# A change to a kernel

A Trainium2 kernel in raw Bass. Each change is traced through the code before it is run; then its result is given, and at the end why.

## The inputs

From the reference program:

~~~python
D_MODEL = 2048
BATCH = 1
SEQ = 256
DEPTH = 1
D_HGRN = D_MODEL // 2
HGRN_HEAD_DIM = 128
HGRN_HEADS = D_HGRN // HGRN_HEAD_DIM
D_CONV = D_MODEL - D_HGRN
D_MIX = D_HGRN + D_CONV
CONV_WIDTH = 3
CHUNK = 64
D_FF = -(-8 * D_MODEL // (3 * 256)) * 256
EPS = 1e-6
SPLIT_SIZES = (D_HGRN, D_HGRN, D_HGRN, D_HGRN, D_HGRN, D_CONV, D_CONV, D_CONV)
D_IN_PROJ = sum(SPLIT_SIZES)
SPLIT_OFFSETS = [int(o) for o in np.cumsum(SPLIT_SIZES)[:-1]]
N_HEADS_MLA = 8
Q_LORA_RANK = 512
KV_LORA_RANK = 512
QK_NOPE_DIM = 128
QK_ROPE_DIM = 64
QK_HEAD_DIM = QK_NOPE_DIM + QK_ROPE_DIM
V_HEAD_DIM = 128
MLA_WIDTH = N_HEADS_MLA * V_HEAD_DIM
N_HEADS_SB = 8
SB_HEAD_DIM = 128
SB_WIDTH = N_HEADS_SB * SB_HEAD_DIM
D_FF_2 = -(-8 * D_MODEL // (3 * 256)) * 256
D_IN = Q_LORA_RANK + KV_LORA_RANK + QK_ROPE_DIM + 3 * SB_WIDTH + 2 * D_MODEL
Q_BLOCK = 128
ROPE_THETA = 10000.0
_drawn_inputs = setup_inputs
def setup_inputs(seed=0):
    out = dict(first_inputs(seed))
    for name, value in second_inputs(seed + 1).items():
        if name != "x":
            out[name + "_2"] = value
    return out
def setup_inputs(seed=0):
    import zlib
    import numpy as np
    out = dict(_drawn_inputs(seed))
    spreads = {}
    factors = {'hgrn_norm_w': 6.934,
     'ffn_norm_w': 4.356,
     'final_norm_w': 2.677,
     'g_norm1_2': 7.138,
     'g_norm2_2': 4.209,
     'g_q_latent_2': 8.0,
     'g_kv_latent_2': 8.0,
     'g_q_head_2': 8.0,
     'g_k_head_2': 8.0}
    for name, (base, spread) in spreads.items():
        noise = np.random.default_rng([zlib.crc32(name.encode()), seed]).standard_normal(out[name].shape)
        drawn = base * np.exp(spread * noise) if base else spread * noise
        out[name] = __import__('jax').numpy.asarray(drawn.astype(out[name].dtype))
    for name, factor in factors.items():
        out[name] = (out[name] * factor).astype(out[name].dtype)
    return out
~~~

## The kernel

This version passes the check below. Parts that the changes do not touch are left out, as marked.

~~~python
from contextlib import ExitStack
import numpy as np
import concourse.bass as bass
from concourse import mybir
F32 = mybir.dt.float32
F32R = mybir.dt.float32r
U8 = mybir.dt.uint8
ALU = mybir.AluOpType
ACT = mybir.ActivationFunctionType
AX_X = mybir.AxisListType.X
ds = bass.ds
P = 128
S = 256
TT = S // P
D = 2048
KT = D // P
NB = 512
# ... lines 18 to 22 left out
HEADS = DH // P
FF = 5632
FKT = FF // P
GH_HEADS = 2
GROUPS = HEADS // GH_HEADS
GW = GH_HEADS * P
LEVELS = 7
NOPE, ROPE, VD = 128, 64, 128
# ... lines 31 to 36 left out
def level_masks():
    r = np.arange(P)[:, None]
    t = np.arange(P)[None, :]
    masks = [(r // (2 << s) == t // (2 << s)) & (r >> s != t >> s) for s in range(LEVELS)]
# ... lines 41 to 44 left out
    before = (r < t).astype(np.float32)
# ... lines 46 to 62 left out
        self.eng, self.sem, self.n, self.shift = eng, sem, 0, 0
    def done(self, ins):
        ins.then_inc(self.sem, 1)
        self.n += 1
        self.eng.wait_ge(self.sem, self.n + self.shift)
# ... lines 68 to 72 left out
def build_program(nc, a, out):
    V, A, T = nc.vector, nc.scalar, nc.tensor
    with ExitStack() as ctx:
        def sb(name, shape, dt=F32, stack=ctx):
            return stack.enter_context(nc.sbuf_tensor(name, shape, dt))
        def sem(name):
            return ctx.enter_context(nc.semaphore(name))
# ... lines 80 to 85 left out
        with ExitStack() as use:
            h_w = sb("h_w", [P, 4 * 4 * P], stack=use)
# ... lines 88 to 92 left out
        masks = sb("masks", [P, LEVELS * P], U8)
# ... lines 94 to 104 left out
        after = plain[:, P:2 * P]
        ones = plain[:, 2 * P:3 * P]
# ... lines 107 to 147 left out
        with ExitStack() as use:
# ... lines 149 to 151 left out
            h_qT = sb("h_qT", [P, 4 * P], stack=use)
            h_kT = sb("h_kT", [P, 2, 4 * P], stack=use)
            h_a = sb("h_a", [P, 4 * P], stack=use)
            h_c = sb("h_c", [P, 4 * P], stack=use)
# ... lines 156 to 198 left out
        with ExitStack() as use:
            acc = use.enter_context(nc.psum_tensor("acc", [P, 2, TT, NB], F32))
            tp = use.enter_context(nc.psum_tensor("tp", [P, 2, NB], F32))
            aux = use.enter_context(nc.psum_tensor("aux", [P, 2, NB], F32))
# ... lines 203 to 217 left out
        sq_done, var_ready, root_ready, norm_ready = sem("squares_done"), sem("variance_ready"), sem("root_ready"), sem("norm_ready")
        tp_ready, stage_ready, op_ready = sem("transposed"), sem("stage_ready"), sem("operand_ready")
# ... lines 220 to 236 left out
        OG = {}
# ... lines 238 to 241 left out
        def sp_chunk(sp, c, i, per, src, n=NB):
# ... lines 243 to 245 left out
        def act_chunk(act, c, i, per, n=NB):
# ... lines 247 to 250 left out
            A.activation(hi[:, k, :, 0:n], raw[:, k, :, 0:n], ACT.Copy).then_inc(hi_ready, 1)
# ... lines 252 to 256 left out
        def pe_chunk(pe, c, i, per, into, kt, first, last, n=NB, left=(op_hi, op_lo), half=None):
            k = c % RING
            pe.wait_ge(lo_ready, i * per + c + 1)
            for t in range(TT):
                for kk in range(CK):
                    lh, ll = (o[:, kt + kk, t * P:(t + 1) * P] for o in left)
                    dst = into[:, t, 0:n]
# ... lines 264 to 277 left out
        def sp_pairs(sp, name, n, src, also=None):
# ... lines 279 to 314 left out
        def norm_squares_only(act, n, t, src=None, into=None):
            A.activation((xn if into is None else into)[:, t], (x if src is None else src)[:, t], ACT.Square, accum_out=small[:, 0, t:t + 1]).then_inc(sq_done, 1)
            act.wait_ge(sq_done, TT * n + t + 1)
# ... lines 318 to 328 left out
        def norm_begin(dve, cd, n):
            dve.wait_ge(sq_done, TT * (n + 1))
# ... lines 331 to 371 left out
        def pe_operand(pe, g0, n, src, only=None):
            for g in range(n) if only is None else only:
# ... lines 374 to 381 left out
                ins.then_inc(tp_ready, 1)
        def act_operand(act, g0, n, scale, bias=None, only=None):
            for g in range(n) if only is None else only:
                G = g0 + g
                act.wait_ge(tp_ready, G + 1)
# ... lines 387 to 398 left out
        def dve_operand(dve, cd, g0, n, kt0, only=None):
# ... lines 400 to 405 left out
        def pe_fed(pe, op, n, src):
            pe_operand(pe, OG[op], n, src, only=range(min(2, n)))
            def feed(k):
                if 0 < k and k + 1 < n:
                    pe_operand(pe, OG[op], n, src, only=[k + 1])
                if k < n:
                    pe.wait_ge(op_ready, OG[op] + k + 1)
            return feed
        def pe_normed(pe, op, n):
            def operand(g):
# ... lines 416 to 418 left out
                for kk in range(CK):
                    for t in range(TT):
                        c = (CK * g + kk) * P
                        dst = tp[:, G % 2, kk * S + t * P:kk * S + (t + 1) * P]
                        ins = T.transpose(dst, xn[:, t, c:c + P], ident)
                ins.then_inc(tp_ready, 1)
            operand(0)
            operand(1)
            def feed(k):
                if 0 < k < 7:
                    operand(k + 1)
                if k < 8:
                    pe.wait_ge(op_ready, OG[op] + k + 1)
# ... lines 432 to 448 left out
        def dve_ada(dve, cd, n, i, k, ring):
# ... lines 450 to 465 left out
            if k == 7:
                if n in ADA_PLAIN and not later(i):
                    dve.sem_inc(ada_folded)
                else:
                    dve.wait_ge(ada_kept, i + n) if n or later(i) else None
                    cd.done(V.transpose(aux[:, 1], ada_acc[:]))
                    V.tensor_reduce(ada_part[:], aux[:, 1].rearrange("p (b t) -> p b t", t=32), AX_X, ALU.add).then_inc(ada_folded, 1)
# ... lines 473 to 482 left out
        def dve_ada_keep(dve, n, i):
            dve.wait_ge(ada_col, i + n + 1)
            c = ds(i * 4 + 4 * n, 4)
            if n in ADA_PLAIN and not later(i):
                V.tensor_tensor(ada[:, c], aux[:, 1, 0:4], bada[:, c], ALU.add).then_inc(ada_kept, 1)
# ... lines 488 to 493 left out
        def dve_ada_at(dve, cd, n, ring, before=True):
# ... lines 495 to 500 left out
        def pe_ada_at(pe, n, before=True):
# ... lines 502 to 509 left out
        REC = (((4 * DH, ACT.Silu), (DH + NB, ACT.Copy), (2 * DH + NB, ACT.Copy)),
               ((NB, ACT.Silu), (3 * DH + NB, ACT.Copy), (4 * DH + NB, ACT.Silu)),
               ((6 * DH, ACT.Copy), (7 * DH, ACT.Copy), (5 * DH, ACT.Copy)),
               ((6 * DH + NB, ACT.Copy), (7 * DH + NB, ACT.Copy), (5 * DH + NB, ACT.Copy)))
        r0 = small[:, 5, 8:8 + TT]
        def x_piece(sp, j):
            c = slice(j * NB, (j + 1) * NB)
# ... lines 517 to 528 left out
        def sp_in1(sp):
            for c in range(4, 32):
                sp_chunk(sp, CH["in1"] + c, 0, 32, in1_src(c // 8, c % 8))
                if c >= 16 and c - 16 in ADA_AT:
                    if ADA_AT[c - 16] == 0:
                        sp.wait_ge(sq_done, TT)
# ... lines 535 to 548 left out
        def pe_start(pe):
            pe.wait_ge(s_ident, 16)
            pe.wait_ge(s_gain, 16)
            T.transpose(aux[:, 0, 0:16], rows[0:16, 0], ident[0:16, 0:16]).then_inc(s_tr, 1)
        def pe_columns(pe):
            pe.wait_ge(s_const, 11 * 16)
            T.transpose(aux[:, 1, 0:C_END], rows[0:C_END, 0], ident[0:C_END, 0:C_END])
            T.transpose(aux[:, 0, P:P + 96], rows[0:96, 1], ident[0:96, 0:96]).then_inc(s_tr, 1)
# ... lines 557 to 561 left out
        def act_columns(act):
            act.wait_ge(s_tr, 2)
            A.activation(cact[:], aux[:, 1, C_C:C_C + KT], ACT.Silu).then_inc(s_cact, 1)
        def dve_start(dve):
            V.memset(small[:, 4, 0:1], 0.0).then_inc(s_zero, 1)
            dve.wait_ge(s_tr, 1)
            V.tensor_copy(cols[:, 0:16], aux[:, 0, 0:16]).then_inc(s_cols, 1)
        def dve_columns(dve):
            dve.wait_ge(s_tr, 2)
            V.tensor_copy(cols[:, 16:C_END], aux[:, 1, 16:C_END]).then_inc(s_cols, 1)
            V.tensor_copy(bada[:], aux[:, 0, P:P + 96]).then_inc(s_cols, 1)
        def dve_tables(dve):
            dve.wait_ge(s_table, 2 * 16)
            V.tensor_copy(masks[:], masks_in[:]).then_inc(s_cols, 1)
# ... lines 576 to 584 left out
        def act_in1(act):
            for c in range(32):
# ... lines 587 to 589 left out
                if c < 8:
                    act_operand(act, OG["h1"], 8, col(C_ATTN), only=[c])
# ... lines 592 to 611 left out
        def dve_in1(dve, cd):
            for c in range(32):
                if c == 0:
                    dve_chunk(dve, CH["in1"], 0, 32)
                    dve_operand_by_tile(dve, cd, OG["h1"], 0)
                elif c < 8:
                    dve_operand(dve, cd, OG["h1"], 8, 0, only=[c])
# ... lines 619 to 624 left out
                if c == 12:
                    norm_end(dve, cd, 0)
                    cd.done(V.tensor_copy(r0, small[:, 3, 0:TT]))
                    for t in range(TT):
                        dve.sem_inc(norm_ready)
# ... lines 630 to 639 left out
        def pe_in1(pe):
            def operand(g):
                if g == 0:
                    pe.wait_ge(s_first, 16)
                elif g % 2 == 0 or g == 1:
                    pe.wait_ge(s_piece[g // 2], 16)
                pe_operand(pe, OG["h1"], 8, x, only=[g])
            operand(0)
            operand(1)
            for b in range(4):
                if b >= 2:
                    pe.wait_ge(acc_free[b % 2], 1)
                for k in range(8):
                    if b == 0:
                        if 0 < k < 7:
                            operand(k + 1)
                        pe.wait_ge(op_ready, OG["h1"] + k + 1)
# ... lines 657 to 668 stand in the diff
        def two_halves(ap, first, apart, h):
            return strided(ap, first, (apart, 2), (2 * h, 4 * P // (2 * h)), (1, h))
        def two_edges(ap, first, apart, h):
            return strided(ap, first, (apart, 2), (2 * h, 4 * P // (2 * h)), (0, h))
        RC = 24
        def rec_chunk(g, k):
            return CH["in1b"] + RC * g + k
        def sp_rec(sp):
            for g in range(GROUPS):
# ... lines 678 to 682 left out
        def act_rec_gates(act, g):
# ... lines 684 to 687 left out
            else:
                act.wait_ge(h_sem["gates"], g)
            if g == 2:
                act.wait_ge(h_sem["blk"], 3)
            A.activation(h_g[:], zz(g), ACT.Abs).then_inc(h_sem["abs"], 1)
            act.wait_ge(h_sem["abs"], g + 1)
            A.activation(h_g[:], h_g[:], ACT.Exp, scale=-1.0).then_inc(h_sem["exp"], 1)
            act.wait_ge(h_sem["exp"], g + 1)
            A.activation(h_g[:], h_g[:], ACT.Ln, bias=1.0).then_inc(h_sem["ln"], 1)
        def act_rec_keys(act, g):
            act.wait_ge(h_sem["k"], g * 2 + 1)
            A.activation(h_k[:], h_k[:], ACT.Exp, scale=-1.0).then_inc(h_sem["k"], 1)
        def act_rec_readout(act, n):
            c0, func = REC[n // 3][n % 3]
            act.wait_ge(chunk_used, CH["in1b"] + 8 * (n + 1))
# ... lines 703 to 714 stand in the diff
        def act_rec(act):
            for g in range(GROUPS):
                last = g == GROUPS - 1
                for k in range(RC):
                    act_chunk(act, rec_chunk(g, k), 0, 4 * RC)
                    if k == 1:
                        if g:
                            act_rec_readout(act, 3 * g - 1)
                        else:
# ... lines 724 to 731 stand in the diff
                        if k == 16:
                            act_rec_gates(act, g + 1)
                        if k == 19:
                            act_rec_keys(act, g + 1)
                    else:
# ... lines 737 to 741 left out
        def dve_rec_keys(dve, cd, g):
            if g == 0:
                dve.wait_ge(acc_free[0], 2)
            if g == 2:
                dve.wait_ge(h_sem["blk"], 4)
            cd.done(V.tensor_copy(h_q[:], PR(0, g)))
            dve.wait_ge(h_sem["ln"], g + 1)
            for t in range(TT):
                ins = V.scalar_tensor_tensor(out=h_k[:, t], in0=zz(g)[:, t], scalar=0.0, in1=h_g[:, t], op0=ALU.max, op1=ALU.add)
                if t == 0:
                    cd.done(ins)
            ins.then_inc(h_sem["k"], 1)
        def dve_rec_gates(dve, cd, g):
# ... lines 755 to 764 stand in the diff
            tk = h_sq[:].rearrange("p (t n) -> p t n", t=TT)
            cd.done(V.tensor_tensor(tk, h_k[:, :, 0], h_k[:, :, 1], ALU.add))
            cd.done(V.tensor_tensor(tk, tk, h_q[:], ALU.mult))
# ... lines 768 to 782 stand in the diff
            kd, qd = h_kd[:, s % 2], h_qd[:, s % 2]
# ... lines 784 to 798 stand in the diff
            v = PR(3 * DH, g)
            for x4 in range(4):
                t, h = x4 // 2, x4 % 2
                c = slice(x4 * P, (x4 + 1) * P)
                ins = V.scalar_tensor_tensor(out=h_o[:, c], in0=v[:, t, h * P:(h + 1) * P], scalar=diag[:, x4:x4 + 1],
                                             in1=tp[:, 0, c], op0=ALU.mult, op1=ALU.add)
            ins.then_inc(h_sem["copied"], 1)
        def dve_rec_norm(dve, cd, g):
            dve.wait_ge(h_sem["copied"], g + 1)
# ... lines 808 to 812 left out
            V.reciprocal(r, v).then_inc(h_sem["var"], 1)
        def dve_rec_y(dve, cd, g):
            v, y, tmp = (small[:, j, 0:4] for j in (1, 3, 4))
            dve.wait_ge(h_sem["root"], g + 1)
# ... lines 817 to 820 left out
            cd.done(V.tensor_tensor(o_heads, o_heads, y.unsqueeze(2).to_broadcast([P, 4, P]), ALU.mult))
            dve.wait_ge(h_sem["blk"], 1 if g < 2 else 6)
            V.tensor_tensor(PR(4 * DH, g), PR(4 * DH, g), h_o[:].rearrange("p (t n) -> p t n", t=TT), ALU.mult).then_inc(h_sem["y"], 1)
        def dve_rec(dve, cd):
            cd.done(V.memset(h_a[:], 0.0))
            D_AT = {6: 0, 7: 1, 9: 2, 11: 3, 13: 4, 15: 5, 16: 6, 18: 7}
            dve.wait_ge(s_cols, 4)
            for g in range(GROUPS):
                last = g == GROUPS - 1
                for k in range(RC):
# ... lines 831 to 849 stand in the diff
                        if D_AT[k] < LEVELS:
                            dve_widen(dve, cd, D_AT[k])
                    if g < 2 and k in ADA_REC:
                        dve_ada(dve, cd, A_REC + g, 0, ADA_REC[k], ada_ring0)
                    if not last:
# ... lines 855 to 860 left out
                    else:
                        if k == 7:
                            dve_conv_input(dve, 0)
                        if k == 15:
                            dve.wait_ge(h_sem["tr"], 3 * GROUPS)
# ... lines 866 to 870 left out
        def pe_rec(pe):
            pe.wait_ge(s_cols, 4)
            def transposed(g, j):
                if j == 2:
                    pe.wait_ge(h_sem["trq"], g * 3 + 1)
                for x4 in range(4):
                    t, h = x4 // 2, x4 % 2
                    src = (h_q[:, t], h_k[:, t, 0], h_k[:, t, 1])[j]
                    ins = T.transpose(tp[:, j % 2, x4 * P:(x4 + 1) * P], src[:, h * P:(h + 1) * P], ident)
                ins.then_inc(h_sem["tr"], 1)
            def gates_turned(g):
                pe.wait_ge(h_sem["gates"], g + 1)
                pe.wait_ge(h_sem["trq"], g * 3 + 3)
                for d in range(2):
                    for x4 in range(4):
                        t, h = x4 // 2, x4 % 2
# ... lines 887 to 895 stand in the diff
                for x4 in range(4):
                    y4 = x4 if s < LEVELS else (x4 + 2) % 4
                    ins = T.matmul(aux[:, s % 2, x4 * P:(x4 + 1) * P], kd[:, x4 * P:(x4 + 1) * P],
# ... lines 899 to 905 stand in the diff
                    pe.wait_ge(h_sem["blk"], 5)
                if g == GROUPS - 1:
                    pe.wait_ge(cv["y"], 3)
                v = PR(3 * DH, g)
                for x4 in range(4):
                    t, h = x4 // 2, x4 % 2
                    vh = [v[:, tt, h * P:(h + 1) * P] for tt in range(TT)]
                    o = tp[:, 0, x4 * P:(x4 + 1) * P]
                    T.matmul(o, h_a[:, x4 * P:(x4 + 1) * P], vh[t], start=True, stop=False)
                    x4o = (x4 + 2) % 4
                    ins = T.matmul(o, h_c[:, x4o * P:(x4o + 1) * P], vh[1 - t], start=False, stop=True)
                ins.then_inc(h_sem["o"], 1)
            for g in range(GROUPS):
                last = g == GROUPS - 1
                pe.wait_ge(h_sem["k"], g * 2 + 2)
                if g:
                    pe.wait_ge(h_sem["copied"], g)
                transposed(g, 0)
                transposed(g, 1)
                for k in range(RC):
                    if k == 0:
                        if g:
                            pe.wait_ge(h_sem["blk"], 3 * g - 1)
                        else:
                            pe.wait_ge(acc_free[0], 2)
                    if k == 8:
                        pe.wait_ge(h_sem["blk"], 3 * g + 1)
                    if k == 16:
                        if g:
                            pe.wait_ge(h_sem["blk"], 3 * g)
                        else:
                            pe.wait_ge(acc_free[1], 2)
                    pe_chunk(pe, rec_chunk(g, k), 0, 4 * RC, acc[:, k // 16], CK * (k % 8), k % 8 == 0, k % 8 == 7)
# ... lines 939 to 945 stand in the diff
                        gates_turned(g)
                    if 5 <= k <= 19 and k % 2:
                        scores(g, (k - 5) // 2)
                    if last:
# ... lines 950 to 956 left out
        cv = {n: sem("conv_" + n) for n in ("u", "tr", "evac", "y", "zero")}
        yr = proj[:, :, 4 * DH:5 * DH]
        cb, cc, ch = (proj[:, :, j * DH:(j + 1) * DH] for j in (5, 6, 7))
        CV_HALF = HEADS // 2
        def conv_bank(m):
            return (tp if m < CV_HALF else aux)[:, m % 2]
        def pe_conv(pe, m):
# ... lines 964 to 970 stand in the diff
            for j, src in enumerate((cc, cb)):
                for t in range(TT):
                    ins = T.transpose(conv_bank(m)[:, (2 * j + t) * P:(2 * j + t + 1) * P], src[:, t, m * P:(m + 1) * P], ident)
            ins.then_inc(cv["tr"], 1)
        def act_conv(act, m):
            if m == 0:
                act.wait_ge(cv["zero"], 1)
            act.wait_ge(cv["tr"], m + 1)
# ... lines 979 to 981 left out
            A.activation(cv_u[:, m % 2, 1:S + 1], conv_bank(m)[:, 0:S], ACT.Copy).then_inc(cv["evac"], 1)
            A.activation(cv_y[:, m % 2], conv_bank(m)[:, 0:S], ACT.Copy, scale=w).then_inc(cv["evac"], 1)
        def dve_conv_input(dve, half):
            dve.wait_ge(h_sem["blk"], 9 if half == 0 else 11)
            c = slice(half * NB, (half + 1) * NB)
# ... lines 987 to 998 left out
        LEFT = (((op2_hi, op2_lo), 0), ((op2_hi, op2_lo), 2)) + tuple(((op_hi, op_lo), kt) for kt in (0, 2, 4, 6, 12, 14))
        def sp_out1(sp):
            for c in range(32):
                b, k = c // 8, c % 8
# ... lines 1003 to 1009 stand in the diff
            for c in range(32):
                if c == 3:
                    act_rec_readout(act, 3 * GROUPS - 1)
                    act_rec_root(act, GROUPS - 1)
                act_chunk(act, CH["out1"] + c, 0, 32)
                if c == 3:
                    act_operand(act, OG["rec"], 4, scale, only=[0, 1])
                    act_conv(act, 4)
                if c == 4:
                    act_conv(act, 5)
                    act_operand(act, OG["rec"], 4, scale, only=[2])
                if c == 5:
                    act_conv(act, 6)
                    act_operand(act, OG["rec"], 4, scale, only=[3])
                if c == 6:
                    act_conv(act, 7)
        def dve_out1(dve, cd):
            readout = readout_add(dve, "out1")
            for c in range(32):
                dve_chunk(dve, CH["out1"] + c, 0, 32)
                if c == 1:
                    dve_copied(dve, GROUPS - 1)
                    dve_rec_norm(dve, cd, GROUPS - 1)
                if c == 2:
                    dve_operand(dve, cd, OG["rec"], 4, 0, only=[0, 1])
                    dve_rec_y(dve, cd, GROUPS - 1)
                if c == 3:
                    dve_conv(dve, cd, 4)
                if c == 4:
                    dve_operand(dve, cd, OG["rec"], 4, 0, only=[2])
                    dve_conv(dve, cd, 5)
                if c == 5:
                    dve_operand(dve, cd, OG["rec"], 4, 0, only=[3])
# ... lines 1043 to 1049 left out
        def pe_out1(pe, ahead):
            def operand(j):
                pe.wait_ge(h_sem["y"], j + 1)
                pe_operand(pe, OG["rec"], 4, yr, only=[j])
            for c in range(32):
                b, k = c // 8, c % 8
                if k == 0:
                    if b < 2:
                        pe.wait_ge(h_sem["blk"], 3 * GROUPS - 1 + b)
                    else:
                        pe.wait_ge(acc_free[b % 2], BL["out1"] // 2 + 1)
                if b == 0:
                    if k in (0, 1):
                        pe.wait_ge(cv["y"], 2 * k + 2)
                    elif k < 6:
                        pe.wait_ge(op_ready, OG["rec"] + k - 1)
                    else:
                        pe.wait_ge(cv["y"], 2 * k - 6)
                left, kt = LEFT[k]
                pe_chunk(pe, CH["out1"] + c, 0, 32, acc[:, b % 2], kt, k == 0, k == 7, left=left)
                if c == 0:
                    pe.wait_ge(h_sem["copied"], GROUPS)
# ... lines 1072 to 1098 left out
        ff = {1: {n: sem("ff1_" + n) for n in ("g", "a", "tr", "ev", "sp")}, 2: {n: sem("ff2_" + n) for n in ("g", "a", "tr", "ev", "sp")}}
        def sp_gu(sp, n, w):
# ... lines 1101 to 1103 left out
            def pair(i, with_ada):
                for m in range(2):
                    for k in range(8):
                        sp_chunk(sp, CH[f"gu{n}"] + 8 * m + k, i, 16, src(i, m, k))
                        if with_ada:
                            if n == 2 and not later(i) and m == 0 and k == 3:
                                sp.wait_ge(op_ready, OG["merged"] + 8)
# ... lines 1111 to 1123 left out
        def act_turn(act, n, i, part):
            f = ff[n]
            if part == 0:
                act.wait_ge(f["tr"], i + 1)
            for m in range(3 * part, min(3 * part + 3, 16)):
                r, q = divmod(m, 4)
                src = f_g[32 * q:32 * q + 32].rearrange("p t (c r x) -> p r c t x", c=4, r=4)[:, r]
                dst = hid[32 * r:32 * r + 32, ds(i * 4, 4), :].rearrange("p c (t q x) -> p q c t x", t=TT, q=4)[:, q]
                A.activation(dst, src, ACT.Copy).then_inc(f["ev"], 1)
# ... lines 1133 to 1139 left out
        def act_gu(act, n, feed, roots=None):
            name, f = f"gu{n}", ff[n]
            p0 = BL[name] % 2
            def pair(i):
                for m in range(2):
                    for k in range(8):
# ... lines 1146 to 1154 left out
                        if m == 1 and k == (4 if roots and not later(i) else 1):
# ... lines 1156 to 1167 left out
                            act.sem_inc(acc_free[p0])
# ... lines 1169 to 1171 left out
        def dve_product(dve, n, i, roots=None):
# ... lines 1173 to 1176 left out
            if later(i):
                dve.wait_ge(f["tr"], i)
# ... lines 1179 to 1186 left out
            dve.sem_inc(acc_free[p1])
        def dve_turn(dve, n, i):
            V.transpose(f_g[:].rearrange("p t n -> p (t n)"), f_a[:].rearrange("p t n -> p (t n)")).then_inc(ff[n]["tr"], 1)
        def dve_gu(dve, cd, n, feed, roots=None, begun=None):
# ... lines 1191 to 1193 left out
            def pair(i, with_ada):
                if with_ada and not isinstance(i, int):
                    cd.enter(i, 1, 9)
                for m in range(2):
                    for k in range(8):
# ... lines 1199 to 1206 left out
                        if roots and not later(i) and m == 1 and k == 3:
                            norm_end(dve, cd, roots)
                            for t in range(TT):
                                dve.sem_inc(norm_ready)
# ... lines 1211 to 1245 left out
        def pe_row(pe, n, base):
            pe.wait_ge(ada_kept, base // 4 + 4)
            T.transpose(aux[0:KT, 0, 0:P], ada[:, base:base + KT], ident).then_inc(row_turned, 1)
        def dve_row(dve, n):
            dve.wait_ge(row_turned, n + 1)
            V.tensor_copy(gt_row[0:KT, 0:P], aux[0:KT, 0, 0:P]).then_inc(row_kept, 1)
# ... lines 1252 to 1254 left out
        def pool_row_in(pool, n):
            pool.wait_ge(row_out, 16 * n + 16)
            pool.dma_start(gt_row[:], gate_rows[n].unsqueeze(0).to_broadcast([P, D])).then_inc(row_in, 16)
# ... lines 1258 to 1266 left out
        def act_dn(act, n):
            f, c0 = ff[n], CH[f"dn{n}"]
            for j in range(STEPS):
# ... lines 1270 to 1274 left out
                A.activation(f_hi[:, j % 2], hid[:, 2 * kc:2 * kc + 2, :], ACT.Copy).then_inc(f["sp"], 1)
# ... lines 1276 to 1288 left out
        def dve_dn(dve, cd, n, lo_done, readout, roots=None):
# ... lines 1290 to 1324 left out
        def dve_modulation(dve, cd, base, gain, kept):
            dve.wait_ge(ada_kept, kept)
# ... lines 1327 to 1346 left out
        def readout_dn1(dve):
            def f(q, m):
# ... lines 1349 to 1351 left out
                if j < 2:
# ... lines 1353 to 1355 left out
                    dve.sem_inc(acc_free[p])
# ... lines 1357 to 1365 left out
                dve.sem_inc(acc_free[p])
# ... lines 1367 to 1481 left out
        sk = {n: sem("stick_" + n) for n in ("in", "tr", "q", "k", "z", "l", "n", "b", "tail", "w", "e", "a", "o", "op")}
        lt = {n: sem("latent_" + n) for n in ("sq", "var", "root", "ready", "tr", "ev", "split")}
        ml = {n: sem("mla_" + n) for n in ("sq", "sum", "var", "root", "in", "v", "tr", "rt", "qk", "kr", "z", "m", "e", "p", "ptr", "pt", "o", "op", "q", "kp")}
# ... lines 1485 to 1507 left out
        def act_read2(act, n, dst, func):
            done2(act, n)
            A.activation(dst, acc[:, bank2(n)], func).then_inc(acc_free[bank2(n)], 1)
# ... lines 1511 to 1515 left out
        def act_latent_root(act):
            act.wait_ge(lt["var"], 1)
            A.activation(small[:, 3, 0:4], small[:, 2, 0:4], ACT.Sqrt).then_inc(lt["root"], 1)
        def act_latent(act, j):
            act.wait_ge(lt["tr"], j + 1)
            for kk in range(CK):
                m = C_GQL + CK * j + kk
                A.activation(latent(j)[:, kk], tp[:, j % 2, kk * S:(kk + 1) * S], ACT.Copy, scale=cols[:, m:m + 1]).then_inc(lt["ev"], 1)
# ... lines 1524 to 1527 left out
        def act_pe(act):
            act.wait_ge(lt["tr"], LG + 1)
            A.activation(k_pe, tp[:, 0, 0:P].rearrange("p (t n) -> p t n", t=TT), ACT.Copy).then_inc(lt["ev"], 1)
# ... lines 1531 to 1533 left out
        def act_fetch(act, g):
            if g:
                act.wait_ge(ml["tr"], g)
                act.wait_ge(ml["rt"], g)
            else:
                act.wait_ge(ml["q"], 1)
                act.wait_ge(ml["kp"], 1)
                act.wait_ge(ml["root"], 2)
            two = slice(2 * g, 2 * g + 2)
            roots = small[:, 3, 0:32].rearrange("p (d t h) -> p d t h", d=2, t=TT)
            A.activation(m_r[:], roots[:, :, :, two], ACT.Copy).then_inc(ml["in"], 1)
# ... lines 1545 to 1570 left out
        def act_stick(act, g, at):
# ... lines 1572 to 1583 left out
            if at == 8:
                act.wait_ge(sk["z"], g + 1)
                A.activation(s_l[:], aux[:, :, 0:TRI], ACT.Abs).then_inc(sk["l"], 1)
# ... lines 1587 to 1593 left out
            if at == 14:
                act.wait_ge(sk["o"], g + 1)
                A.activation(y_b[:, 2 * g:2 * g + 2, :], aux[:, :, 0:S], ACT.Copy).then_inc(sk["op"], 1)
        def act_second(act):
            h2 = lambda g: act_operand(act, OG["h2"], 8, lambda m: mod[:, m:m + 1], lambda m: ada[:, m:m + 1], only=[g])
            merged = lambda g: act_operand(act, OG["merged"], 8, None, only=[g])
            for G in range(G_END):
# ... lines 1601 to 1605 left out
                if n is not None:
# ... lines 1607 to 1611 left out
                    elif n == 2:
                        done2(act, 2)
                        A.activation(shared[0:ROPE], acc[0:ROPE, bank2(2), 0, 0:S], ACT.Copy).then_inc(acc_free[bank2(2)], 1)
# ... lines 1615 to 1640 left out
                if G == G_SB + 2:
                    act.wait_ge(acc_free[bank2(10)], freed2(10))
                    A.activation(k_sq[:, :, 6:8], kvv[:, :, 6:8, 0:NOPE], ACT.Square).then_inc(ml["sq"], 1)
                    act.wait_ge(ml["var"], 1)
                    A.activation(small[:, 3, 0:32], small[:, 2, 0:32], ACT.Sqrt).then_inc(ml["root"], 1)
# ... lines 1646 to 1708 left out
        def dve_mla(dve, cd, g, at):
            if at == 3:
# ... lines 1711 to 1713 left out
                V.tensor_copy(m_rt[0:ROPE], aux[0:ROPE]).then_inc(ml["kr"], 1)
# ... lines 1715 to 1721 left out
            if at == 6:
                dve.wait_ge(ml["e"], g * 4 + 4)
                cd.done(V.reciprocal(m_st[:, 0], m_st[:, 2]))
                for t, seg in SEGS:
                    n = seg.stop - seg.start
                    V.tensor_tensor(m_s[:, :, seg], m_s[:, :, seg], m_st[:, 0, :, t:t + 1].to_broadcast([P, GH_HEADS, n]), ALU.mult).then_inc(ml["p"], 1)
            if at == 10:
# ... lines 1729 to 1731 left out
                V.tensor_tensor(l, aux[:, :, 0:S], h.bitcast(F32), ALU.subtract).then_inc(ml["op"], 1)
        def dve_stick(dve, cd, g, at):
            if at == 6:
                dve.wait_ge(sk["q"], g + 1)
                V.tensor_copy(s_qk[:, :, S:2 * S], tp[:, :, S:2 * S]).then_inc(sk["k"], 1)
# ... lines 1737 to 1742 left out
            if at == 11:
                dve.wait_ge(sk["b"], g + 1)
                dve.wait_ge(sk["tail"], g + 1)
                V.tensor_tensor(s_b[:], s_b[:], tp[:, :, 0:TRI], ALU.subtract).then_inc(sk["w"], 1)
# ... lines 1747 to 1749 left out
        def dve_second(dve, cd, out_readout):
            merged = lambda g: dve_operand(dve, cd, OG["merged"], 8, 0, only=[g])
            after = dve_second_steps(dve, "in2", xw2)
            for G in range(G_END):
# ... lines 1754 to 1777 left out
                if G == G_UP + 6:
# ... lines 1779 to 1783 left out
                    dve_rope_sums(cd, m_kr[:].unsqueeze(2), 1).then_inc(ml["kp"], 1)
# ... lines 1785 to 1801 left out
                if G == G_SB + 2:
# ... lines 1803 to 1809 left out
                    dve.sem_inc(ml["root"])
# ... lines 1811 to 1818 left out
                if G in (G_PP + 2, G_PP + 3):
                    if G == G_PP + 2:
                        dve.wait_ge(sk["op"], GROUPS)
# ... lines 1822 to 1847 left out
        def pe_latent(pe, j):
            pe.wait_ge(lt["ready"], 2 * (j // 2) + 2)
            if j < 2:
                pe.wait_ge(stage_ready, CK * (OG["h2"] + 8))
# ... lines 1852 to 1856 left out
            ins.then_inc(lt["tr"], 1)
        def pe_key_rope(pe):
# ... lines 1859 to 1862 left out
            ins.then_inc(lt["tr"], 1)
        def pe_mla(pe, g, at):
            if at == 0:
# ... lines 1866 to 1876 left out
                ins.then_inc(ml["tr"], 1)
# ... lines 1878 to 1882 left out
            if at == 2:
                pe.wait_ge(ml["qk"], 2 * g + 2)
                pe.wait_ge(ml["kr"], g + 1)
                for h in range(GH_HEADS):
                    for t, seg in SEGS:
                        dst = aux[:, h, seg]
# ... lines 1889 to 1904 left out
        def pe_stick(pe, g, at):
            if at == 3:
# ... lines 1907 to 1909 left out
                else:
                    pe.wait_ge(ml["pt"], GROUPS)
# ... lines 1912 to 1915 left out
                ins.then_inc(sk["tr"], 1)
            if at == 5:
# ... lines 1918 to 1921 left out
                else:
                    pe.wait_ge(ml["op"], GROUPS)
# ... lines 1924 to 1939 left out
        def pe_merged(pe, g):
# ... lines 1941 to 1948 left out
            ins.then_inc(tp_ready, 1)
        def pe_key_product(pe, c, b):
            pe.wait_ge(lo_ready, c + 1)
            wh, wl = all_tiles(hi, c), all_tiles(lo, c)
            dst = acc[0:ROPE, b % 2, 0, 0:S]
# ... lines 1954 to 1958 left out
        def pe_second(pe, h2):
            n = 0
            for G in range(G_END):
# ... lines 1962 to 1979 left out
                elif G < G_OUT:
                    k = (G - G_PP) % 4
                    if (G - G_PP) % 8 < 4:
                        pe.wait_ge(ml["op"], GROUPS)
                        pe_chunk(pe, c, 0, 4, into, CK * (k % 2), k == 0, k == 3, left=(ya_hi[k // 2], ya_lo[k // 2]))
# ... lines 1985 to 1987 left out
                else:
                    k = (G - G_OUT) % 8
                    if G < G_OUT + 8:
                        pe.wait_ge(op_ready, OG["merged"] + k + 1)
# ... lines 1992 to 2000 left out
                for g in range(GROUPS):
# ... lines 2002 to 2057 left out
        def _(dve):
# ... lines 2059 to 2067 left out
            def readout2(name, q0):
                def f(i, m):
# ... lines 2070 to 2075 left out
                    c = slice(j * NB, (j + 1) * NB)
                    if j < 3:
                        whole()
                    if j == 3:
# ... lines 2080 to 2087 left out
                        dve.sem_inc(acc_free[p])
                        dve.wait_ge(added, q0 + j + TT)
                        return
                    V.tensor_tensor(gt_tmp[:], acc[:, p], gt_row[:, c].unsqueeze(1).to_broadcast([P, TT, NB]), ALU.mult).then_inc(acc_free[p], 1)
# ... lines 2092 to 2099 left out
            def ffn2_feed(k):
                if k == 0:
                    dve_operand_by_tile(dve, cd, OG["ffn2"], 0)
                elif k < 8:
                    dve_operand(dve, cd, OG["ffn2"], 8, 0, only=[k])
# ... lines 2105 to 2119 left out
            pe_gu(pe, 1, ffn1_feed)
            pe_dn(pe, 1, dn_lo[1])
            pe_second(pe, pe_normed(pe, "h2", 1))
            pe_gu(pe, 2, pe_normed(pe, "ffn2", 2))
            pe_dn(pe, 2, dn_lo[2])
# ... lines 2125 to 2130 stand in the diff
            pool.dma_start(m_const[:], a["k_mla"]).then_inc(m_load, 16)
            pool.dma_start(m_pos[:], a["positions_2"][0].rearrange("(t p) -> p t", p=P), allow_slow_non_contiguous=True).then_inc(m_load, 16)
            pool.wait_ge(ada_col, A_GU2)
            pool.dma_start(m_gq[:], a["g_q_head_2"][:, NOPE:QH].to_broadcast([P, ROPE])).then_inc(m_gain, 16)
            pool.dma_start(m_gk[:], a["g_k_head_2"][:, NOPE:QH].to_broadcast([P, ROPE])).then_inc(m_gain, 16)
# ... lines 2136 to 2151 left out
~~~

## The check

Each version is built for the chip and then run in the instruction-level simulator with its race detector on. The run must end, and the outputs must be finite and agree with the reference within bounds. A version can fail by a data race, a semaphore race, a deadlock, NaN or inf, wrong values, a read of memory that it has not written, or a refusal by the build. The simulator fills memory that was never written with NaN and refuses most reads of bytes that still belong to an earlier tile.

## Change 1, to the kernel above

~~~diff
--- before.py
+++ after.py
@@ -657,12 +657,14 @@
                     pe_chunk(pe, CH["in1"] + 8 * b + k, 0, 32, acc[:, b % 2], CK * k, k == 0, k == 7)
                     if b == 0 and k == 3:
                         pe_columns(pe)
-        h_sem = {n: sem("rec_" + n) for n in ("abs", "exp", "ln", "k", "gates", "tr", "trq", "x", "e", "d", "s", "a", "o", "var", "root", "blk", "copied", "alone", "y")}
+        h_sem = {n: sem("rec_" + n) for n in ("abs", "exp", "ln", "k", "gates", "ones", "kept", "tr", "trq", "x", "e", "d", "s", "a", "o", "var", "root", "blk", "copied", "alone", "y")}
         def PR(c0, g):
             return proj[:, :, ds(g * GW + c0, GW)]
         def zz(g):
             return proj[:, :, DH:3 * DH].rearrange("p t (d n) -> p t d n", d=2)[:, :, :, ds(g * GW, GW)]
         ST = LEVELS + 1
+        DVE_KEEPS = 5
+        ACT_KEEPS = ST - DVE_KEEPS
         W_AS, W_AP, W_BS, W_BP = (j * 4 * P for j in range(4))
         def strided(ap, first, *dims):
             return bass.AP(ap.tensor, ap.offset + first, [list(ap.ap[0])] + [list(d) for d in dims])
@@ -703,12 +705,30 @@
             act_scaled(act, c0, acc[:, 1 if n % 3 == 2 else 0], func).then_inc(h_sem["blk"], 1)
         def act_rec_factors(act, g):
             if g:
-                act.wait_ge(h_sem["d"], 3 * ST * g)
+                act.wait_ge(h_sem["d"], 2 * ST * g)
             else:
                 act.wait_ge(tp_ready, OG["h1"] + 8)
             for d, first in ((0, W_AP), (1, W_BS)):
                 act.wait_ge(h_sem["x"], 2 * g + d + 1)
                 A.activation(h_w[:, first:first + 4 * P], tp[:, d], ACT.Exp).then_inc(h_sem["e"], 1)
+        def act_trq(act, g, j):
+            dst = (h_qT[:], h_kT[:, 0], h_kT[:, 1])[j]
+            if g:
+                act.wait_ge(h_sem["d"], 2 * ST * g)
+            act.wait_ge(h_sem["tr"], g * 3 + j + 1)
+            A.activation(dst, tp[:, j % 2], ACT.Copy).then_inc(h_sem["trq"], 1)
+        def act_keep(act, g, s):
+            act.wait_ge(h_sem["s"], g * ST + s + 1)
+            if s == LEVELS:
+                A.activation(h_c[:], aux[:, s % 2], ACT.Copy).then_inc(h_sem["kept"], 1)
+                return
+            h = 1 << s
+            for b in range(P // (2 * h)):
+                for r, c in ((2 * b, 2 * b + 1), (2 * b + 1, 2 * b)):
+                    rows_, cols_ = slice(r * h, (r + 1) * h), slice(c * h, (c + 1) * h)
+                    dst = h_a[rows_].rearrange("p (x n) -> p x n", x=4)[:, :, cols_]
+                    ins = A.activation(dst, aux[rows_, s % 2].rearrange("p (x n) -> p x n", x=4)[:, :, cols_], ACT.Copy)
+            ins.then_inc(h_sem["kept"], 1)
         def act_rec_root(act, g):
             act.wait_ge(h_sem["var"], g + 1)
             A.activation(small[:, 3, 0:4], small[:, 2, 0:4], ACT.Sqrt).then_inc(h_sem["root"], 1)
@@ -724,8 +744,15 @@
                             act_in1_readout(act, 3)
                     if k == 2 and g:
                         act_rec_root(act, g - 1)
+                    if k == 3:
+                        act_trq(act, g, 0)
+                        act_trq(act, g, 1)
+                    if k == 4:
+                        act_trq(act, g, 2)
                     if k == 6:
                         act_rec_factors(act, g)
+                    if k in (19, 21, 23):
+                        act_keep(act, g, DVE_KEEPS + (k - 19) // 2)
                     if k in (9, 17):
                         act_rec_readout(act, 3 * g + (k - 9) // 8)
                     if not last:
@@ -755,10 +782,6 @@
             for t in range(TT):
                 ins = V.scalar_tensor_tensor(out=zz(g)[:, t], in0=zz(g)[:, t], scalar=0.0, in1=h_g[:, t], op0=ALU.min, op1=ALU.subtract)
             ins.then_inc(h_sem["gates"], 1)
-        def dve_trq(dve, g, j):
-            dst = (h_qT[:], h_kT[:, 0], h_kT[:, 1])[j]
-            dve.wait_ge(h_sem["tr"], g * 3 + j + 1)
-            V.tensor_copy(dst, tp[:, j % 2]).then_inc(h_sem["trq"], 1)
         diag = small[:, 5, 16:20]
         def dve_diagonal(dve, cd, g):
             dve.wait_ge(h_sem["k"], g * 2 + 2)
@@ -768,15 +791,14 @@
             cd.done(V.tensor_reduce(diag, h_sq[:].rearrange("p (x n) -> p x n", x=4), AX_X, ALU.add))
         def dve_keep(dve, cd, g, s):
             dve.wait_ge(h_sem["s"], g * ST + s + 1)
-            if s < LEVELS:
-                dve.sem_inc(h_sem["alone"])
-                mk = masks[:, s * P:(s + 1) * P].unsqueeze(1).to_broadcast([P, 4, P])
-                cd.done(V.copy_predicated(h_a[:].rearrange("p (x n) -> p x n", x=4), mk, aux[:, s % 2].rearrange("p (x n) -> p x n", x=4)))
-                dve.sem_inc(h_sem["a"])
-            else:
-                V.tensor_copy(h_c[:], aux[:, s % 2]).then_inc(h_sem["a"], 1)
+            dve.sem_inc(h_sem["alone"])
+            mk = masks[:, s * P:(s + 1) * P].unsqueeze(1).to_broadcast([P, 4, P])
+            cd.done(V.copy_predicated(h_a[:].rearrange("p (x n) -> p x n", x=4), mk, aux[:, s % 2].rearrange("p (x n) -> p x n", x=4)))
+            dve.sem_inc(h_sem["a"])
         def dve_decay(dve, cd, g, s):
             if s == 0:
+                dve.wait_ge(h_sem["trq"], 3 * g + 3)
+                dve.wait_ge(h_sem["ones"], g + 1)
                 dve.wait_ge(h_sem["e"], 2 * g + 2)
             if g or s >= 2:
                 dve.wait_ge(h_sem["s"], g * ST + max(s - 1, 0))
@@ -784,15 +806,21 @@
             h = 1 << s if s < LEVELS else GW
             V.tensor_tensor(two_halves(kd, 0, h, h), two_halves(h_kT[:], 0, 4 * P + h, h), two_halves(h_w[:], W_AS, W_BP - W_AS + h, h),
                             ALU.mult).then_inc(h_sem["d"], 1)
-            left, right = ((lambda ap, j=j: ap.rearrange("p (b two h) -> p b two h", two=2, h=h)[:, :, j, :]) for j in range(2))
-            V.tensor_tensor(right(qd), right(h_qT[:]), right(h_w[:, W_AP:W_AP + 4 * P]), ALU.mult).then_inc(h_sem["d"], 1)
-            V.tensor_tensor(left(qd), left(h_qT[:]), left(h_w[:, W_BS:W_BS + 4 * P]), ALU.mult).then_inc(h_sem["d"], 1)
+            V.tensor_tensor(two_halves(qd, h, -h, h), two_halves(h_qT[:], h, -h, h), two_halves(h_w[:], W_AP + h, W_BS - W_AP - h, h),
+                            ALU.mult).then_inc(h_sem["d"], 1)
         def dve_widen(dve, cd, s):
             h = 1 << s
             outer = two_halves(h_w[:], W_AS, W_BP - W_AS + h, h)
             cd.done(V.tensor_tensor(outer, outer, two_edges(h_w[:], W_AP + 2 * h - 1, W_BS - W_AP - 2 * h + 1, h), ALU.mult))
             inner = two_halves(h_w[:], W_AP + h, W_BS - W_AP - h, h)
             cd.done(V.tensor_tensor(inner, inner, two_edges(h_w[:], W_AP + h - 1, W_BS - W_AP + 1, h), ALU.mult))
+        def pool_ones(pool):
+            pool.wait_ge(tp_ready, OG["h1"] + 8)
+            pool.wait_ge(sq_done, TT)
+            for g in range(GROUPS):
+                if g:
+                    pool.wait_ge(h_sem["d"], 2 * ST * g)
+                nc.gpsimd.memset(strided(h_w[:], W_AS, (W_BP - W_AS, 2), (1, 4 * P)), 1.0).then_inc(h_sem["ones"], 1)
         o_heads = h_o[:].rearrange("p (x n) -> p x n", x=4)
         def dve_copied(dve, g):
             dve.wait_ge(h_sem["o"], g + 1)
@@ -831,19 +859,14 @@
                     dve_chunk(dve, rec_chunk(g, k), 0, 4 * RC)
                     if k == 0 and g:
                         dve_rec_norm(dve, cd, g - 1)
-                    if k == 2:
-                        dve_trq(dve, g, 0)
-                        dve_trq(dve, g, 1)
                     if k == 3:
                         if g < 3:
                             dve_ada_keep(dve, A_IN1 + g, 0)
-                        dve_trq(dve, g, 2)
                     if k == 4 and g:
                         dve_rec_y(dve, cd, g - 1)
                     if k == 5:
                         dve_diagonal(dve, cd, g)
-                        cd.done(V.memset(strided(h_w[:], W_AS, (W_BP - W_AS, 2), (1, 4 * P)), 1.0))
-                    if k >= 8 and k % 2 == 0:
+                    if k >= 8 and k % 2 == 0 and k // 2 - 4 < DVE_KEEPS:
                         dve_keep(dve, cd, g, k // 2 - 4)
                     if k in D_AT:
                         dve_decay(dve, cd, g, D_AT[k])
@@ -887,9 +910,13 @@
                         ins = T.transpose(tp[:, d, x4 * P:(x4 + 1) * P], zz(g)[:, t, d, h * P:(h + 1) * P], ident)
                     ins.then_inc(h_sem["x"], 1)
             def scores(g, s):
-                pe.wait_ge(h_sem["d"], 3 * (ST * g + s + 1))
-                if g or s >= 2:
-                    pe.wait_ge(h_sem["a"], g * ST + max(s - 1, 0))
+                pe.wait_ge(h_sem["d"], 2 * (ST * g + s + 1))
+                if 2 <= s < 2 + DVE_KEEPS:
+                    pe.wait_ge(h_sem["a"], g * DVE_KEEPS + s - 1)
+                elif s >= 2:
+                    pe.wait_ge(h_sem["kept"], g * ACT_KEEPS + s - 1 - DVE_KEEPS)
+                elif g:
+                    pe.wait_ge(h_sem["kept"], g * ACT_KEEPS - 1 + s)
                 if s == 1:
                     pe.wait_ge(ada_kept, min(g + 1, 3))
                 kd, qd = h_kd[:, s % 2], h_qd[:, s % 2]
@@ -899,7 +926,8 @@
                                    qd[:, y4 * P:(y4 + 1) * P], start=True, stop=True)
                 ins.then_inc(h_sem["s"], 1)
             def output(g):
-                pe.wait_ge(h_sem["a"], (g + 1) * ST)
+                pe.wait_ge(h_sem["a"], (g + 1) * DVE_KEEPS)
+                pe.wait_ge(h_sem["kept"], (g + 1) * ACT_KEEPS)
                 if g < 2:
                     pe.wait_ge(acc_free[1], 2)
                 else:
@@ -939,7 +967,7 @@
                     if k == 1:
                         if g < 3:
                             if g:
-                                pe.wait_ge(h_sem["a"], g * ST)
+                                pe.wait_ge(h_sem["kept"], g * ACT_KEEPS)
                             pe_ada(pe, A_IN1 + g, 0)
                         transposed(g, 2)
                     if k == 3:
@@ -964,7 +992,7 @@
             if m in (0, CV_HALF):
                 pe.wait_ge(cv["u"], 1 + m // CV_HALF)
             if m == CV_HALF:
-                pe.wait_ge(h_sem["a"], GROUPS * ST)
+                pe.wait_ge(h_sem["kept"], GROUPS * ACT_KEEPS)
                 pe.wait_ge(h_sem["blk"], 3 * GROUPS)
             elif m >= 2:
                 pe.wait_ge(cv["y"], m - 1)
@@ -1003,7 +1031,7 @@
                 sp_chunk(sp, CH["out1"] + c, 0, 32, w_out[WK[k]][:, :, b * NB:(b + 1) * NB])
                 if c in (5, 7, 10, 15):
                     if c == 5:
-                        sp.wait_ge(h_sem["a"], GROUPS * ST)
+                        sp.wait_ge(h_sem["kept"], GROUPS * ACT_KEEPS)
                     x_piece(sp, (5, 7, 10, 15).index(c))
         def act_out1(act):
             scale = col(C_HN)
@@ -2125,6 +2153,7 @@
         @block.gpsimd
         def _(pool):
             pool_row_loads(pool)
+            pool_ones(pool)
             pool.wait_ge(chunk_used, CH["dn1"] + 8)
             pool.dma_start(wrow[:], a["final_norm_w"].unsqueeze(0).to_broadcast([P, D])).then_inc(s_row, 16)
             pool.wait_ge(op_ready, OG["h2"] + 8)
~~~

### Trace

1. Hunks in order.
- Semaphores `ones` and `kept` are added, with DVE_KEEPS = 5 and ACT_KEEPS = 8 - 5 = 3.
- `act_rec_factors` waits on `d` at 2·ST·g. `act_trq` (h_qT, h_kT from tp) and `act_keep` (h_a, h_c from aux) are new.
- `act_rec` calls trq at k = 3 and 4, and keep at k = 19, 21, 23 for s = 5, 6, 7.
- `dve_trq` is removed, `dve_keep` handles s = 0..4, and `dve_decay` waits on `trq` and `ones` and makes two increments of `d`.
- `pool_ones` writes the W_AS and W_BP parts of h_w.
- `scores`, `output`, `pe_rec` k = 1, `pe_conv` and `sp_out1` have new waits. The gpsimd block calls `pool_ones`.

2. Count of `d`. Each decay has two `then_inc(h_sem["d"], 1)`, and eight decays per group give 16. `scores(g, s)` waits 2(8g+s+1): 2 at (0,0), 28 at (1,5), 64 at (3,7). Factors, trq and ones wait 16g, the total after the previous group. The numbers agree.

3. Is the merged qd product the same arithmetic? `two_halves(qd, h, -h, h)` visits offset h, then 0. The h_w operand starts at W_AP+h and steps W_BS-W_AP-h, so its second half starts at W_BS. That is right × AP and left × BS, as the removed pair had. At s = 7, h = 256 gives dims (2)(1)(256), offsets 256 and 0. Every address is in range.

4. Do the ACT transposes keep their buffers safe? PE fills tp bank 0 (j=0), bank 1 (j=1), then bank 0 again (j=2) after `trq` reaches 3g+1. ACT waits on `tr` at 3g+j+1 each time. `gates_turned` waits for 3g+3 before overwriting both banks. The h_qT and h_kT overwrite waits for `d` at 16g, the last reads of the previous group. ACT reaches k = 3 before PE needs more than trq 3g+1 at k = 1; PE has then issued chunks 0 and 1. `dve_decay` s = 0 gains `wait_ge(h_sem["trq"], 3 * g + 3)`, so the cross-engine read is covered.

5. Ones: Pool waits `d` at 16g, and the last widen precedes decay 7 on DVE with `cd.done`, so that wait covers both the reads and the in-place writes. DVE waits `ones` at g+1 before reading. ACT writes the other two parts. The memset is SBUF only, legal for GpSimd. For g = 0 the memory's earlier user is guarded by `tp_ready` and `sq_done`; the allocation lines are left out. The body of `pool_row_loads` is also left out, so whether it blocks late cannot be settled from print.

6. Does `act_keep` select the mask's elements? Level 5: h = 32, b = 0, 1, pairs (0,1),(1,0),(2,3),(3,2), four activations starting at partitions 0, 32, 64, 96. Level 6: h = 64, pairs (0,1),(1,0). The mask is same block of 2h with different half, which is the same set. ACT may read PSUM and write SBUF. Level 7 copies aux bank 1 to h_c whole.

7. Aux bank reuse. scores(2) waits `a` ≥ 5g+1, keep 0 done; scores(6) waits 5g+5, keep 4 done; scores(7) waits `kept` ≥ 3g+1, keep 5 done. In group 1, scores(0) waits kept ≥ 2 (keep 6) and scores(1) waits 3 (keep 7). Each bank is read out before it is rewritten, and PE, DVE and ACT stay on different banks: keep 4 reads bank 0 while keep 5 reads bank 1. No collision arises here.

8. h_a now has two writers. Is DVE's keep 4 ordered with ACT's keep 5? Keep 4 is `V.copy_predicated(h_a[:]...)` over all of h_a [128, 512], at DVE k = 16. Keep 5 writes h_a[0:32] columns 32..63 of each x, and so on, after `act.wait_ge(h_sem["s"], g * ST + 6)`. For g = 0 that is s ≥ 6, meaning scores(5) is done. scores(5) waited `a` ≥ 5·0+5-1 = 4, that is keeps 0..3 only, and `d` ≥ 12, decay 5, issued at DVE k = 15. Keep 4 comes later, at k = 16, before decay 6. Nothing in this chain contains keep 4. ACT never waits on `a`.

9. Does another ACT wait before k = 19 imply keep 4? The readout at k = 17 has n = 1 and waits `chunk_used` ≥ base+16, chunks 0..15, whose lo parts precede DVE k = 16. The gates at k = 16 wait on sems of earlier work. `act_rec_keys` at k = 19 stands after the keep in the loop. What remains is `act_chunk` 19 itself: it depends on ring reuse. With RING = 2 it would need chunk 17 used, whose `lo_ready` follows keep 4. With RING = 3 it needs chunk 16, whose `dve_chunk` precedes keep 4; with 4, chunk 15. RING is in left-out lines. `sp_in1` starting at `range(4, 32)` hints at four chunks loaded ahead, so at a ring deeper than two.

10. Are the accesses really the same bytes? The predicate leaves the off-block elements of level 5 alone, but the instruction's destination pattern names all of h_a. Keep 5's rows and columns lie inside it, so the two writes overlap for a checker of access patterns. Bank separation does not help SBUF.

11. Other pairs on h_a: keep 6 waits scores(6), which waited for keep 4. Keep 0 of group g+1 follows scores(0), which waited kept 3g+2 and stands behind `output(g)` on PE. `output` waits 5(g+1) and 3(g+1), all eight keeps. The first memset of h_a precedes every `a`. These are ordered.

12. Remaining waits: PE k = 1 waits kept 3g, the end of ACT's previous k = 23; `pe_conv` and `sp_out1` wait 12 = 4·3. Keep 7 being complete implies scores(7), hence keeps 0..5. No wait exceeds its total, and no cycle shows in print.

13. Weighing: counts, values and PSUM banks hold. The one open place is keep 4 on DVE against keep 5 on ACT over h_a, with no semaphore of its own between them. Only a two-deep chunk ring would order them by accident. A data race is the forecast; if the ring does order them, a pass is the alternative.

Verdict before the run: it fails with a data race (chance of passing: 36 in 100).

### Result

The version failed with a data race.

~~~text
RaceCondition: Single-core race (core 0)
WRITE(h_a) without proper synchronization with prior op WRITE(h_a) which is DVE instruction #150, but this WRITE is only synchronized with DVE instructions through #144.
Prior Instruction I-5443 : DVE CopyPredicated out=[dt.float32@h_a_set:[[512, 128], [1, 512]]] in=[dt.uint8@masks_set+512:[[896, 128], [0, 4], [1, 128]], dt.float32@aux_set:[[1024, 128], [1, 512]]]  update:S[dve_step]++1
Current Instruction I-2222 : ACT Activation wait:S[rec_s]>=6 out=[dt.float32@h_a_set+32:[[512, 32], [128, 4], [1, 32]]] in=[dt.float32@aux_set+544:[[1024, 32], [128, 4], [1, 32]], 0, 1, 0] func=ActivationFunctionType.Copy 
~~~

## Trying a fix

Step 8 found it: the ACT Activation waiting `rec_s` >= 6 is keep 5 of group 0, ordered only through DVE #144, while keep 4's CopyPredicated over `h_a` is #150. `act_keep` must wait for all `DVE_KEEPS` increments of `a` in its group.

~~~diff
--- before.py
+++ after.py
@@ -719,4 +719,5 @@
             A.activation(dst, tp[:, j % 2], ACT.Copy).then_inc(h_sem["trq"], 1)
         def act_keep(act, g, s):
+            act.wait_ge(h_sem["a"], (g + 1) * DVE_KEEPS)
             act.wait_ge(h_sem["s"], g * ST + s + 1)
             if s == LEVELS:
~~~

`a` reaches 5(g+1) only after `cd.done` of keep 4, so every ACT write of `h_a` follows it; the next group's keep 0 already follows `kept`. Keep 4 needs scores(4) and DVE chunk 16, both ahead of ACT's k = 19, so no cycle is seen. The remaining risk is a later fault the race hid, in shared `aux` use or left-out lines. A pass is more likely. Chance of passing: 83 in 100.

The patched version passed the check.

The run confirms that the added wait closes the race and that nothing behind it fails the check; the patched version was not run on a chip. It cures the fault: `a` reaches 5(g+1) only after keep 4 of that group is complete. It gives up any overlap of keep 4 with keep 5. At s = 6 and 7 the wait adds no order, since ACT has already passed it at s = 5, so it could stand just before `h = 1 << s`.

## Why change 1 failed

The rule comes from the check's message: overlapping writes from two engines need a synchronization between them. Before the change all eight keeps ran on DVE, each predicated copy closed by `cd.done`. Levels 4 and 5 select disjoint elements, so on a chip the values survive either order if `copy_predicated` leaves unselected bytes untouched; if it writes them back, ACT's data can be lost. Which holds was not run.

The trace in hindsight. Step 8 decided it, and step 10 rightly counted the predicated copy's whole destination pattern. The waits counted in steps 2, 7 and 11 agree with the code.

Step 9 left the case open on RING, which is not printed. The message settles that no ring wait brought ACT as far as keep 4. Step 5's doubt about `pool_row_loads` and the earlier user of `h_w` is settled for the simulator by the pass of the patched version, which keeps `pool_ones` as the change wrote it, but not for a chip.

To carry over. When part of a series of in-place updates moves to another engine, check the first moved update against the last one left behind: where its input's producer runs on a third engine, as PE here, a wait on that producer covers only the updates that the producer's engine has waited for by then, directly or through other waits, here keeps 0 to 3. For the race detector, count a predicated copy's whole destination pattern as written.
